# A change to a kernel

A Trainium2 kernel in raw Bass. Each change is traced through the code before it is run; then its result is given, and at the end why.

## The inputs

From the reference program:

~~~python
D_MODEL = 1024
BATCH = 1
SEQ = 256
DEPTH = 1
DEC_BATCH = 8
DEC_SEQ = 1
PAST_LEN = 2048
PAGE_SIZE = 128
C_CONF = D_MODEL
CONF_GROUPS = 16
K_CONF = 31
D_INNER = D_MODEL
SSM_HEAD_DIM = 64
N_SSM_HEADS = D_INNER // SSM_HEAD_DIM
N_SSM_GROUPS = 4
D_STATE = 128
K_SSM = 4
CHUNK = 128
CONV_DIM = D_INNER + 2 * N_SSM_GROUPS * D_STATE
D_MIX = C_CONF + D_INNER
IN_COLS = 2 * C_CONF + D_INNER + CONV_DIM + N_SSM_HEADS
N_EXPERT_GROUPS = 4
EXPERTS_PER_GROUP = 4
N_EXPERTS = N_EXPERT_GROUPS * EXPERTS_PER_GROUP
TOP_K = 2
D_FF_EXPERT = D_MODEL // 2
PLE_DIM = 256
EPS = 1e-6
kernel_name = 'hybrid_conv_ssd_hmoe_step'
~~~

The reference program's inputs, by name, type and shape:

~~~text
x_prompt: float32 [1, 256, 1024]
x_sample: float32 [8, 1, 1024]
p_prompt: float32 [1, 1, 256, 256]
p_sample: float32 [1, 8, 1, 256]
state_conf_conv: float32 [1, 8, 30, 1024]
state_ssm_conv: float32 [1, 8, 3, 2048]
state_ssm: float32 [1, 8, 16, 64, 128]
g_mix: float32 [1, 1024]
w_in: float32 [1, 1024, 5136]
conf_dw_w: float32 [1, 31, 1024]
conf_dw_b: float32 [1, 1024]
conf_ln_g: float32 [1, 1024]
conf_ln_b: float32 [1, 1024]
ssm_conv_w: float32 [1, 4, 2048]
ssm_conv_b: float32 [1, 2048]
dt_bias: float32 [1, 16]
a_log: float32 [1, 16]
d_skip: float32 [1, 16]
ssm_norm_g: float32 [1, 1024]
w_out: float32 [1, 2048, 1024]
g_ffn: float32 [1, 1024]
w_rg: float32 [1, 1024, 4]
b_rg: float32 [1, 4]
w_re: float32 [1, 1024, 16]
b_re: float32 [1, 16]
w_gate_e: float32 [1, 16, 1024, 512]
w_up_e: float32 [1, 16, 1024, 512]
w_down_e: float32 [1, 16, 512, 1024]
g_ple: float32 [1, 1024]
w_ple_gate: float32 [1, 1024, 1024]
w_ple: float32 [1, 256, 1024]
g_final: float32 [1024]
~~~

## The kernel

This version passes the check below. Parts that the changes do not touch are left out, as marked.

~~~python
from contextlib import ExitStack
import numpy as np
import concourse.bass as bass
from concourse import mybir
ALU = mybir.AluOpType
ACT = mybir.ActivationFunctionType
AX = mybir.AxisListType
F32 = mybir.dt.float32
I32 = mybir.dt.int32
P = 128
D = 1024
KD = D // P
NPR = 256
NSM = 8
T = NPR + NSM
KC = 31
KS = 4
NH = 16
HD = 64
NG = 4
NX = 16
Q = 128
NE = 16
CAP = 64
MAXQ = -(-T // CAP)
PAIRS = NE // 2
FF = 512
EPS = 1e-6
SLOT = 2048
MIXR = 4
MOER = 12
# ... lines 32 to 41 stand in the diff
_at = 0
for _n, _w in (("g_mix", 8), ("conv_b", 8), ("ln_g", 8), ("ln_b", 8), ("ssm_g", 8), ("g_ffn", 8), ("g_ple", 8),
# ... lines 44 to 46 left out
NPRM = _at
def build(nc, xT, pT, w_in, w_dt, w_out, w_moe, w_router, b_router, w_pleg, w_ple, params, hparams,
          conf_s, ssm_s, state_s, yT, conf_p_out, ssm_p_out, h_p_out, conf_s_out, ssm_s_out, h_s_out):
    with ExitStack() as ctx:
        def sb(name, shape, dt=F32):
            return ctx.enter_context(nc.sbuf_tensor(name, shape, dt))
        def sem(name):
            return ctx.enter_context(nc.semaphore(name))
        ring = sb("ring", [P, MOER, SLOT])
        h = sb("h", [P, KD, T])
        u = sb("u", [P, KD, T])
        prm = sb("prm", [P, NPRM])
        ident = sb("ident", [P, P])
        mean_k = sb("mean_k", [P, P])
# ... lines 61 to 66 stand in the diff
        xraw_s = sb("xraw_s", [P, NX, KS, NSM])
        xbc = sb("xbc", [P, NX, T])
        btok = sb("btok", [P, 2, NG, P])
        hst = sb("hst", [P, D])
        cbm = sb("cbm", [P, 2, NG, P])
        mexp = sb("mexp", [P, 2, 4, P])
# ... lines 73 to 79 stand in the diff
        htok = sb("htok", [P, 6, NH])
        chd = sb("chd", [P, KD, 16])
        dtx = sb("dtx", [P, KD, NSM])
        wdt = sb("wdt", [P, KD, NH])
        scratch = ring[:, MIXR:MOER, :].rearrange("p a b -> p (a b)")
# ... lines 85 to 90 stand in the diff
        xdt = x0[:, 0:2 * D].rearrange("p (c n) -> p c n", c=2)
        xdec = x0[:, 2 * D:4 * D].rearrange("p (c n) -> p c n", c=2)
        a0 = xbc[:, :, :].rearrange("p a b -> p (a b)")
# ... lines 94 to 105 left out
        before = c0[:, 896:1024]
# ... lines 107 to 117 left out
        tot = r0[:, 510:526]
# ... lines 119 to 128 stand in the diff
        SC = [7, 2]
        def par(name, i=0, n=None):
            a, w = PRM[name]
            return prm[:, a + i:a + i + (1 if n is None else n)]
        in_x, in_prm, in_h, in_dt, in_cs, in_ss, in_st, in_wr, in_p = [sem("in_" + n) for n in
            ("x", "prm", "hparams", "wdt", "conf_s", "ssm_s", "state", "router", "ple")]
        consts = sem("consts")
        mix_loaded = [sem(f"mix_loaded{i}") for i in range(MIXR)]
        sq_ready = sem("sq_ready")
        stat_ready = sem("stat_ready")
        rs_ready = sem("rs_ready")
        u_ready = sem("u_ready")
        proj_ready = sem("proj_ready")
        proj_evac = sem("proj_evac")
        glu_ready = sem("glu_ready")
# ... lines 144 to 147 left out
        conv_done = sem("conv_done")
        conv_s_done = sem("conv_s_done")
        xconv_done = sem("xconv_done")
        xbc_ready = sem("xbc_ready")
        ln_mean = sem("ln_mean")
        ln_xc = sem("ln_xc")
        ln_sq = sem("ln_sq")
        ln_var = sem("ln_var")
        ln_rs = sem("ln_rs")
        ln_n = sem("ln_n")
        a_out_ready = sem("a_out_ready")
# ... lines 159 to 170 left out
        dif_ready = sem("dif_ready")
        exp_ready = sem("exp_ready")
        ea_ready = sem("ea_ready")
# ... lines 174 to 177 left out
        y_ready = sem("y_ready")
        hp_done = sem("hp_done")
# ... lines 180 to 186 left out
        y_s_ready = sem("y_s_ready")
        ycat_ready = sem("ycat_ready")
        gsq_ready = sem("gsq_ready")
# ... lines 190 to 195 stand in the diff
            ("conf_p", "ssm_p", "h_p", "conf_s", "ssm_s", "h_s", "y")]
        log_psum = sem("log_psum")
        utok_psum = sem("utok_psum")
        utok_ready = sem("utok_ready")
        r_dve = sem("r_dve")
        r_act = sem("r_act")
        assigned = sem("assigned")
        pos_psum = sem("pos_psum")
# ... lines 204 to 217 left out
        ytok_ready = sem("ytok_ready")
# ... lines 219 to 224 stand in the diff
        gate_psum = sem("gate_psum")
        gate_sig = sem("gate_sig")
        gate_mul = sem("gate_mul")
        h_ple = sem("h_ple")
        yo_ready = sem("yo_ready")
        block = ctx.enter_context(nc.Block())
        @block.sync
        def _(sp):
# ... lines 233 to 240 stand in the diff
                src = w_in[n] if n < NWIN else w_out[n - NWIN]
                sp.dma_start(ring[:, n % MIXR, :], src).then_inc(mix_loaded[n % MIXR], 16)
            last_user = {n % MIXR: n for n in range(NWIN + NWOUT)}
            for j in range(MOER):
                s = MOE_SLOT[j]
# ... lines 246 to 252 stand in the diff
                    sp.wait_ge(snew_ready, KD)
                else:
                    sp.wait_ge(out_h_s, 16 * KD)
                    sp.wait_ge(y_s_ready, KD)
                sp.dma_start(ring[:, s, :], w_moe[0, j]).then_inc(moe_loaded[j], 16)
# ... lines 258 to 261 left out
            sp.wait_ge(routes, 1)
            end = sp.value_load(nsteps[0:1, 0:1], min_val=PAIRS, max_val=PAIRS * MAXQ)
            with sp.If(end > PAIRS):
                with sp.Fori(PAIRS, end, PAIRS) as first:
                    with sp.Fori(0, PAIRS) as pair:
# ... lines 267 to 276 stand in the diff
        def _(pool):
# ... lines 278 to 290 left out
            pool.dma_start(glu_s[:, :, 0:KC - 1, :], conf_s).then_inc(in_cs, 16)
            pool.dma_start(xraw_s[:, :, 0:KS - 1, :], ssm_s).then_inc(in_ss, 16)
            pool.dma_start(state, state_s).then_inc(in_st, 16)
            def new_states(i):
                pool.wait_ge(outer_ready, i + 1)
# ... lines 296 to 308 stand in the diff
                    pool.dma_start(ssm_s_out, xraw_s[:, :, 1:, :]).then_inc(out_ssm_s, 16)
# ... lines 310 to 312 left out
            pool.wait_ge(glu_ready, KD)
            pool.dma_start(conf_p_out, glu[:, :, NPR:]).then_inc(out_conf_p, 16)
            pool.dma_start(conf_s_out, glu_s[:, :, 1:, :]).then_inc(out_conf_s, 16)
            for i in range(2, KD):
# ... lines 317 to 326 stand in the diff
            g.iota(iota_s, [[1, P]], base=0, channel_multiplier=0, allow_small_or_imprecise_dtypes=True)
            g.iota(iota4, [[1, 4]], base=0, channel_multiplier=0, allow_small_or_imprecise_dtypes=True)\
                .then_inc(pool_self, 1)
# ... lines 330 to 338 stand in the diff
            n_self = [0]
            def link(ins):
# ... lines 341 to 359 stand in the diff
            act.wait_ge(dt_act, 1)
            a.activation(hs[:, 1, :], hs[:, 0, :], ACT.Abs).then_inc(dt_act, 1)
            act.wait_ge(dt_act, 2)
            a.activation(hs[:, 1, :], hs[:, 1, :], ACT.Exp, scale=-1.0).then_inc(dt_act, 1)
            a.activation(hp[:, 1:2], hp[:, 1:2], ACT.Exp).then_inc(dt_act, 1)
            def evacuate(s):
                kind, i = W_IN_ORDER[s]
                if kind == "g" and i >= 2:
                    act.wait_ge(glu_ready, i - 1)
                for q in range(2):
                    n = 2 * s + q
                    bank = n % 4 if s < NEARLY else n % 2
                    act.wait_ge(proj_ready, n + 1)
                    if kind == "g":
                        ins = a.activation(asg[:, q, i % 2, :], ps[:, bank, 0:T], ACT.Sigmoid if q else ACT.Copy)
                    elif kind == "x":
                        a.activation(xraw[:, 2 * i + q, KS - 1:], ps[:, bank, 0:NPR], ACT.Copy)
                        ins = a.activation(xraw_s[:, 2 * i + q, KS - 1, :], ps[:, bank, NPR:T], ACT.Copy)
# ... lines 378 to 386 stand in the diff
                        a.activation(hs[:, 4, c * Q:(c + 1) * Q], hs[:, 3, c * Q:(c + 1) * Q], ACT.Exp, scale=-1.0,
                                     bias=hs[:, 3, (c + 1) * Q - 1:(c + 1) * Q])
                    a.activation(hs[:, 4, NPR:T], hs[:, 5, NPR:T], ACT.Exp).then_inc(dt_act, 1)
            def exp_of(i):
                act.wait_ge(dif_ready, i + 1)
# ... lines 392 to 397 left out
            def decode(i):
# ... lines 399 to 406 left out
                for b in range(NSM):
                    ins = a.activation(outer[:, i % 2, b, :], ps[:, 2 + b // 4, (b % 4) * P:(b % 4 + 1) * P], ACT.Copy,
                                       scale=dtx[:, i, b:b + 1])
                ins.then_inc(outer_ready, 1)
            def keep_c(gr):
                act.wait_ge(cbc_psum, gr + 1)
                if gr >= 2:
                    act.wait_ge(y_s_ready, 2 * gr - 2)
# ... lines 415 to 421 stand in the diff
            act.wait_ge(xconv_done, NX // 2 + 1)
            a.activation(xbc[:, :, NPR:T], xbc[:, :, NPR:T], ACT.Silu).then_inc(xbc_ready, 1)
# ... lines 424 to 428 left out
            for i in range(2 * NG):
# ... lines 430 to 436 left out
                else:
# ... lines 438 to 458 stand in the diff
            a.activation(e2, t1, ACT.Exp).then_inc(r_act, 1)
            for t in range(2):
# ... lines 461 to 471 stand in the diff
                act.wait_ge(xg_psum, step + 1)
                a.activation(xg.rearrange("p (b c) n -> p b (c n)", b=2), ps[:, 5:7, :], ACT.Copy).then_inc(xg_ready, 1)
                act.wait_ge(hidt_psum, step)
                a.activation(hidt, ps[:, 2, :].rearrange("p (k n) -> p k n", k=4), ACT.Copy).then_inc(hidt_ready, 1)
# ... lines 476 to 493 stand in the diff
            tr = nc.tensor.transpose
            def mean_of(x, bank, w, n0=0, n=KD):
# ... lines 496 to 504 stand in the diff
                ins = mm(ps[0:NH, 7, 0:T], wdt[:, k, :], u[:, k, :], start=(k == 0), stop=(k == KD - 1))
            ins.then_inc(dt_ready, 1)
            def project(s):
                pe.wait_ge(mix_loaded[s % MIXR], 16 * (s // MIXR + 1))
                wv = ring[:, s % MIXR, :].rearrange("p (k n) -> p k n", k=KD)
# ... lines 510 to 516 stand in the diff
                    ins.then_inc(proj_ready, 1)
            def spread(i):
                c, gr = divmod(i, NG)
# ... lines 520 to 549 left out
            def spread_rows(m, gr, out_sem):
                if m == 12:
                    pe.wait_ge(outer_ready, 2 * gr + 2)
                elif gr:
                    pe.wait_ge(cbc_ready, gr)
# ... lines 555 to 557 left out
                for b in range(NSM):
# ... lines 559 to 565 stand in the diff
                for c in range(2):
# ... lines 567 to 597 left out
            for i in range(2 * NG):
# ... lines 599 to 603 left out
                else:
# ... lines 605 to 636 stand in the diff
# ... lines 637 to 656 left out
            def gather():
                for c in range(KD):
                    for t, (_, tn) in enumerate(TOK):
# ... lines 660 to 665 stand in the diff
            pe.wait_ge(routes, 1)
            end = pe.value_load(nsteps[0:1, 1:2], min_val=PAIRS + 1, max_val=PAIRS * MAXQ + 1)
# ... lines 668 to 673 stand in the diff
# ... lines 674 to 711 left out
# ... lines 712 to 738 stand in the diff
            n_self = [0]
            def link(ins):
                n_self[0] += 1
                ins.then_inc(dve_self, 1)
                dve.wait_ge(dve_self, n_self[0])
            def mark(ins):
# ... lines 745 to 757 stand in the diff
# ... lines 758 to 791 left out
            def decode_conv(j):
                dve.wait_ge(glu_ready, j + 1)
                pr = prod[:, 0:KC * NSM].rearrange("p (k b) -> p k b", k=KC)
                link(v.tensor_tensor(pr, glu_s[:, j], cw[:, j * KC:(j + 1) * KC].unsqueeze(2).to_broadcast([P, KC, NSM]),
                                     ALU.mult))
                link(v.tensor_reduce(cat[:, j, NPR:T], pr.rearrange("p k b -> p b k"), AX.X, ALU.add))
                v.tensor_scalar(cat[:, j, NPR:T], cat[:, j, NPR:T], par("conv_b", j), None, ALU.add)\
                    .then_inc(conv_s_done, 1)
# ... lines 800 to 818 left out
            def conv(j, k0, k1):
# ... lines 820 to 830 stand in the diff
                    if k < 2:
                        ins = v.tensor_scalar(acc, src, w, None if q else par("conv_b", j), ALU.mult,
                                              *(() if q else (ALU.add,)))
                    else:
                        dve.wait_ge(dve_self, at_tap[q])
                        ins = v.scalar_tensor_tensor(out=acc, in0=src, scalar=w, in1=acc, op0=ALU.mult, op1=ALU.add)
                    at_tap[q] = mark(ins)
# ... lines 838 to 851 stand in the diff
            v.tensor_tensor(hs[:, E, 0:NPR], hs[:, DT, 0:NPR], hs[:, DEC, 0:NPR], ALU.mult).then_inc(hrow_ready, 1)
# ... lines 853 to 908 left out
            def decode(i):
# ... lines 910 to 919 left out
                v.scalar_tensor_tensor(out=cat[:, 8 + i, NPR:T], in0=xbc[:, i, NPR:T], scalar=par("d_skip", i),
                                       in1=cat[:, 8 + i, NPR:T], op0=ALU.mult, op1=ALU.add).then_inc(y_s_ready, 1)
            dve.wait_ge(xbc_ready, NX // 2 + 1)
# ... lines 923 to 964 stand in the diff
# ... lines 965 to 1021 left out
            link(v.tensor_scalar(nr, mc, float(CAP), None, ALU.is_gt))
# ... lines 1023 to 1028 stand in the diff
                    ins = v.tensor_scalar(sel[:, t, :], iota_s, gs1[:, t, :], None, ALU.is_equal)
# ... lines 1030 to 1035 left out
            dve.wait_ge(m_out_ready, KD)
            link(make_sel())
            add_sel().then_inc(sel_ready, 1)
            dve.wait_ge(utok_psum, 3)
            v.tensor_copy(utok[0:NSM, 2, :].rearrange("p (b n) -> p b n", b=2), ps[0:NSM, 4:6, :])\
                .then_inc(utok_ready, 1)
            dve.sem_inc(sc_added[0], 1)
            dve.sem_inc(sc_added[1], 1)
            dve.sem_inc(selt_ready, 1)
            dve.wait_ge(routes, 1)
            end = dve.value_load(nsteps[0:1, 1:2], min_val=PAIRS + 1, max_val=PAIRS * MAXQ + 1)
            steps = dve.value_load(nsteps[0:1, 0:1], min_val=PAIRS, max_val=PAIRS * MAXQ)
            with dve.Fori(1, end) as step:
# ... lines 1049 to 1066 left out
                for c in range(KD):
                    dve.wait_ge(sc_psum[c % 2], 4 * step - 3 + c // 2)
                    v.tensor_tensor(h[:, c, :], h[:, c, :], ps[:, SC[c % 2], 0:T], ALU.add).then_inc(sc_added[c % 2], 1)
            dve.wait_ge(sc_added[0], 4 * steps + 1)
            dve.wait_ge(sc_added[1], 4 * steps + 1)
# ... lines 1072 to 1080 stand in the diff
    f = lambda a: np.asarray(a)
# ... lines 1082 to 1084 left out
    def slots(w, k, n):
        w = f(w)
        return w.reshape(k, P, w.shape[1] // n, n).transpose(2, 1, 0, 3).reshape(-1, P, k * n)
# ... lines 1088 to 1095 left out
    prm = [col(x["g_mix"], 8), col(x["conf_dw_b"], 8), col(x["conf_ln_g"], 8), col(x["conf_ln_b"], 8),
           col(x["ssm_norm_g"], 8), col(x["g_ffn"], 8), col(x["g_ple"], 8), col(x["g_final"], 8),
           col(np.repeat(f(x["d_skip"])[0], HD), 8), col(x["ssm_conv_b"], 16),
           feat(f(x["conf_dw_w"])[0], 8).reshape(P, -1), feat(f(x["ssm_conv_w"])[0], 16).reshape(P, -1)]
    rows = lambda a, b: np.concatenate([f(a).reshape(NPR, -1), f(b).reshape(NSM, -1)], axis=0)
    ar = {
        "xT": feat(rows(x["x_prompt"], x["x_sample"]), KD),
# ... lines 1103 to 1114 stand in the diff
        "ssm_s": feat(f(x["state_ssm_conv"])[0].transpose(1, 0, 2), NX),
# ... lines 1116 to 1144 left out
~~~

## The check

Each version is built for the chip and then run in the instruction-level simulator with its race detector on. The run must end, and the outputs must be finite and agree with the reference within bounds. A version can fail by a data race, a semaphore race, a deadlock, NaN or inf, wrong values, a read of memory that it has not written, or a refusal by the build. The simulator fills memory that was never written with NaN and refuses most reads of bytes that still belong to an earlier tile.

## Change 1, to the kernel above

~~~diff
--- before.py
+++ after.py
@@ -32,10 +32,11 @@
 NWIN = 20
 NWOUT = 8
 MOE_SLOT = [8, 4, 5, 6, 7, 9, 10, 11, 0, 1, 2, 3]
-W_IN_ORDER = [(kind, i) for g in range(4) for kind, i in (("g", g), ("x", 2 * g), ("x", 2 * g + 1))] + \
-             [("g", g) for g in range(4, 8)] + [("z", i) for i in range(4)]
-NEARLY = 12
+W_IN_ORDER = [(c[0], int(c[1])) for c in "g0 x0 x1 g1 x2 x3 g2 g3 x4 x5 g4 x6 x7 g5 g6 g7 z0 z1 z2 z3".split()]
+NEARLY = 13
 SLOT_AFTER = {0: 14, 2: 15, 4: 16, 5: 17, 6: 18, 7: 19}
+POOL_CONV = 2
+NORM_BANK = [None, 4, 0, 4, 4]
 AT = {ki: n for n, ki in enumerate(W_IN_ORDER)}
 TOK = [(0, 128), (128, 128), (256, 8)]
 PRM = {}
@@ -61,6 +62,7 @@
         mean_g = sb("mean_g", [P, P])
         causal = sb("causal", [P, P])[:, :]
         eps = sb("eps", [P, 1])
+        warm = sb("warm", [P, 12])
         glu = sb("glu", [P, KD, KC - 1 + NPR])
         cat = sb("cat", [P, 2 * KD, T])
         xraw = sb("xraw", [P, NX, KS - 1 + NPR])
@@ -73,7 +75,6 @@
         ea = sb("ea", [P, 4, P])
         prod = sb("prod", [P, 256])
         asg = sb("asg", [P, 2, 2, T])
-        lnv = asg[:, :, :, :].rearrange("p a b n -> p (a b) n")
         cdec = sb("cdec", [P, 4])
         hp = sb("hp", [NH, 2])
         hs = sb("hs", [NH, 6, T])
@@ -85,6 +86,8 @@
         state = scratch[:, 0:8192].rearrange("p (j b n) -> p j b n", j=KD, b=NSM)
         outer = scratch[:, 8192:10240].rearrange("p (q b n) -> p q b n", q=2, b=NSM)
         glu_s = scratch[:, 10240:12224].rearrange("p (j k b) -> p j k b", j=KD, k=KC)
+        part = outer[:, :, :, :].rearrange("p q b n -> p q (b n)")
+        part_sum = scratch[:, 14336:14336 + 4 * NPR]
         zs = scratch[:, 12224:12224 + KD * T].rearrange("p (j n) -> p j n", j=KD)
         cbc = scratch[:, 14336:16384].rearrange("p (q b n) -> p q b n", q=2, b=NSM)
         x0 = xraw[:, :, :].rearrange("p a b -> p (a b)")
@@ -119,10 +122,13 @@
         mc = r0[:, 526:527]
         nr = r0[:, 527:528]
         iota4 = r0[:, 528:532]
-        nsteps = sb("nsteps", [P, 2], I32)
-        pt = cat[:, 8:10, :]
-        sg = cat[:, 10:12, :]
+        nsteps = sb("nsteps", [P, 3], I32)
+        pt = btok[:, :, :, :].rearrange("p c g n -> p (c g n)")[:, 0:2 * T].rearrange("p (k n) -> p k n", k=2)
+        w_ple_k = [hst[:, :], cbm[:, :, :, :].rearrange("p c g n -> p (c g n)")]
+        pw = cat[:, 8:16, :]
+        sg = a0[:, 0:4 * T].rearrange("p (q n) -> p q n", q=4)
         yo = cat[:, 0:8, :]
+        sq2 = x0[:, 0:KD * T].rearrange("p (j n) -> p j n", j=KD)
         ps = ctx.enter_context(nc.psum_tensor("ps", [P, 8, 512], F32))
         XT = [2, 3, 5, 6]
         BC = [4, 7]
@@ -190,6 +196,7 @@
         gstat = sem("gstat")
         grs = sem("grs")
         m_out_ready = sem("m_out_ready")
+        out_used = sem("out_used")
         o_psum = sem("o_psum")
         o_added = sem("o_added")
         out_conf_p, out_ssm_p, out_h_p, out_conf_s, out_ssm_s, out_h_s, out_y = [sem("out_" + n) for n in
@@ -219,6 +226,13 @@
         sc_psum = [sem(f"sc_psum{q}") for q in range(2)]
         sc_added = [sem(f"sc_added{q}") for q in range(2)]
         selw_parts = sem("selw_parts")
+        part_ready = sem("part_ready")
+        part_used = sem("part_used")
+        pconv_done = sem("pconv_done")
+        g_root = sem("g_root")
+        ln_root = sem("ln_root")
+        pw_psum = sem("pw_psum")
+        pw_ready = sem("pw_ready")
         gs_moved = sem("gs_moved")
         sel_half = sem("sel_half")
         ple_loaded = sem("ple_loaded")
@@ -233,8 +247,12 @@
             def read(n):
                 if n < NWIN:
                     sp.wait_ge(proj_ready, 2 * n + 2)
+                elif n < NWIN + NWOUT // 2:
+                    sp.wait_ge(out_used, n - NWIN + 1)
                 else:
-                    sp.wait_ge(o_psum, n - NWIN + 1)
+                    sp.wait_ge(o_psum, 2 * (n - NWIN - NWOUT // 2) + 2)
+            for i in range(2):
+                sp.dma_start(h[:, 4 * i:4 * i + 4, :], xT[:, 4 * i:4 * i + 4, :]).then_inc(in_x, 16)
             for n in range(NWIN + NWOUT):
                 if n >= MIXR:
                     read(n - MIXR)
@@ -246,7 +264,7 @@
                 if s < MIXR:
                     read(last_user[s])
                 elif s >= 9:
-                    sp.wait_ge(ycat_ready, 1)
+                    sp.wait_ge(ycat_ready, NG)
                     sp.wait_ge(out_conf_s, 16)
                     sp.wait_ge(y_s_ready, KD)
                 elif s == 8:
@@ -267,10 +285,13 @@
                         for j in range(MOER):
                             sp.wait_ge(moe_used[j], first + pair)
                             sp.dma_start(ring[:, MOE_SLOT[j], :], w_moe[pair, j]).then_inc(moe_loaded[j], 16)
-            for i in range(5):
+            for i in range(4):
                 sp.wait_ge(moe_used[i], end)
-                sp.dma_start(ring[:, MOE_SLOT[i], :], w_pleg[i] if i < 4 else w_ple).then_inc(ple_loaded, 16)
-            sp.wait_ge(out_y, 16 * KD)
+                sp.dma_start(ring[:, MOE_SLOT[i], :], w_pleg[i]).then_inc(ple_loaded, 16)
+            for j in range(0, KD, 2):
+                sp.wait_ge(yo_ready, j + 2)
+                sp.dma_start(yT[:, j:j + 2], yo[:, j:j + 2]).then_inc(out_y, 16)
+            sp.wait_ge(out_y, 16 * KD // 2)
             for s, n in ((out_conf_p, 1), (out_ssm_p, 1), (out_h_p, 1), (out_conf_s, 1), (out_ssm_s, 1), (out_h_s, KD)):
                 sp.wait_ge(s, 16 * n)
         @block.gpsimd
@@ -296,13 +317,30 @@
                 g.tensor_tensor(state[:, i], state[:, i], outer[:, i % 2], ALU.add).then_inc(snew_ready, 1)
                 pool.wait_ge(snew_ready, i + 1)
                 pool.dma_start(h_s_out[:, i], state[:, i]).then_inc(out_h_s, 16)
+            def add_part(q):
+                n = min(4, KC - 4 * q) * NPR
+                pool.wait_ge(part_ready, q + 1)
+                if q > 1:
+                    pool.wait_ge(part_used, q - 1)
+                g.tensor_tensor(part_sum[:, 0:n], part_sum[:, 0:n], part[:, q % 2, 0:n], ALU.add).then_inc(part_used, 1)
             pool.wait_ge(in_cs, 16)
             for j in range(KD):
                 pool.wait_ge(proj_evac, 2 * AT["g", j] + 2)
                 g.tensor_tensor(glu[:, j, KC - 1:], asg[:, 0, j % 2, 0:NPR], asg[:, 1, j % 2, 0:NPR], ALU.mult)
                 g.tensor_tensor(glu_s[:, j, KC - 1, :], asg[:, 0, j % 2, NPR:T], asg[:, 1, j % 2, NPR:T],
                                 ALU.mult).then_inc(glu_ready, 1)
-                if j == 3:
+                if j == POOL_CONV:
+                    for q in range(1, 4):
+                        add_part(q)
+                if j == POOL_CONV + 1:
+                    for q in range(4, 8):
+                        add_part(q)
+                    for n in (2 * NPR, NPR):
+                        pool.wait_ge(part_used, 7 + (n == NPR))
+                        out = part_sum[:, 0:n] if n > NPR else cat[:, POOL_CONV, 0:NPR]
+                        g.tensor_tensor(out, part_sum[:, 0:n], part_sum[:, n:2 * n], ALU.add)\
+                            .then_inc(part_used if n > NPR else pconv_done, 1)
+                if j == 4:
                     pool.wait_ge(proj_evac, 2 * NEARLY)
                     pool.dma_start(ssm_p_out, xraw[:, :, NPR:]).then_inc(out_ssm_p, 16)
                     pool.wait_ge(in_ss, 16)
@@ -317,10 +355,14 @@
                 new_states(i)
             pool.wait_ge(hp_done, NG)
             pool.dma_start(h_p_out, hst[:, :]).then_inc(out_h_p, 16)
-            pool.wait_ge(m_out_ready, KD)
+            pool.wait_ge(ln_n, 4)
             pool.wait_ge(out_conf_p, 16)
             pool.dma_start(wr, w_router).then_inc(in_wr, 16)
             pool.dma_start(br, b_router).then_inc(in_wr, 16)
+            pool.wait_ge(out_h_p, 16)
+            pool.dma_start(pt, pT).then_inc(in_p, 16)
+            for k in range(2):
+                pool.dma_start(w_ple_k[k], w_ple[k]).then_inc(in_p, 16)
             g.memset(ones, 1.0)
             g.memset(before, 1.0)
             g.memset(r0[:, 0:528], 0.0)
@@ -330,9 +372,6 @@
             pool.wait_ge(pool_self, 2)
             g.affine_select(out=before, in_=before, compare_op=ALU.is_gt, fill=0.0, base=0,
                             pattern=[[1, P]], channel_multiplier=-1).then_inc(consts, 1)
-            for j in range(KD):
-                pool.wait_ge(yo_ready, j + 1)
-                pool.dma_start(yT[:, j], yo[:, j]).then_inc(out_y, 16)
         @block.scalar
         def _(act):
             a = nc.scalar
@@ -341,19 +380,25 @@
                 n_self[0] += 1
                 ins.then_inc(act_self, 1)
                 act.wait_ge(act_self, n_self[0])
-            act.dma_start(h[:, :, :], xT).then_inc(in_x, 16)
             act.dma_start(prm[:, :], params).then_inc(in_prm, 16)
             act.dma_start(wdt[:, :, :], w_dt).then_inc(in_dt, 16)
             act.dma_start(hp[:, :], hparams).then_inc(in_h, 16)
-            act.wait_ge(in_x, 16)
-            a.activation(cat[:, 0:8, :], h[:, :, :], ACT.Square).then_inc(sq_ready, 1)
-            def inv_root(i, bank, wait_sem, out_sem, n=1):
-                act.wait_ge(wait_sem, i)
-                act.wait_ge(consts, 1)
-                link(a.activation(lnv[:, 0:n, :], ps[:, bank:bank + n, 0:T], ACT.Ln, bias=eps[:, 0:1]))
-                a.activation(ps[:, bank:bank + n, 0:T], lnv[:, 0:n, :], ACT.Exp, scale=-0.5).then_inc(out_sem, 1)
-                act.wait_ge(out_sem, i)
-            inv_root(1, 4, stat_ready, rs_ready)
+            n_warm = [0]
+            def load_table(func):
+                a.activation(warm[:, n_warm[0]:n_warm[0] + 1], eps[:, 0:1], func)
+                n_warm[0] += 1
+            def square(i, c, out):
+                a.activation(out[:, c, :], h[:, c, :], ACT.Square).then_inc(sq_ready, 1)
+            def root(i):
+                act.wait_ge(stat_ready, i)
+                o = ps[:, NORM_BANK[i], 0:T]
+                a.activation(o, o, ACT.Sqrt, bias=eps[:, 0:1]).then_inc(rs_ready, 1)
+            act.wait_ge(consts, 1)
+            load_table(ACT.Sqrt)
+            for c in range(KD):
+                act.wait_ge(in_x, 16 * (c // 4 + 1))
+                square(1, c, cat)
+            root(1)
             act.wait_ge(dt_ready, 1)
             act.wait_ge(in_h, 16)
             a.activation(hs[:, 0, :], ps[0:NH, 7, 0:T], ACT.Identity, bias=hp[:, 0:1]).then_inc(dt_act, 1)
@@ -378,9 +423,26 @@
                     else:
                         ins = a.activation(zs[:, 2 * i + q, :], ps[:, bank, 0:T], ACT.Silu)
                     ins.then_inc(proj_evac, 1)
+            def products(q):
+                act.wait_ge(glu_ready, POOL_CONV + 1)
+                act.wait_ge(in_prm, 16)
+                if q >= 3:
+                    act.wait_ge(part_used, q - 2)
+                for k in range(4 * q, min(4 * q + 4, KC)):
+                    dst = part[:, q % 2] if q else part_sum
+                    src, w = glu[:, POOL_CONV, k:k + NPR], par("conv_w", POOL_CONV * KC + k)
+                    out = dst[:, (k - 4 * q) * NPR:(k - 4 * q + 1) * NPR]
+                    if k == 0:
+                        ins = a.activation(out, src, ACT.Identity, scale=w, bias=par("conv_b", POOL_CONV))
+                    else:
+                        ins = a.activation(out, src, ACT.Copy, scale=w)
+                ins.then_inc(part_ready, 1)
             act.wait_ge(pool_self, 1)
+            batches = {6: (0,), 7: (1, 2), 8: (3, 4), 9: (5, 6), 10: (7,)}
             for s in range(NEARLY):
                 evacuate(s)
+                for q in batches.get(s, ()):
+                    products(q)
                 if s == 5:
                     act.wait_ge(dt_dve, 1)
                     for c in range(2):
@@ -415,7 +477,6 @@
                 a.activation(cbc[:, gr % 2].rearrange("p (a b) n -> p a (b n)", a=2), ps[:, 2:4, :], ACT.Copy)\
                     .then_inc(cbc_ready, 1)
             evacuate(NEARLY)
-            evacuate(NEARLY + 1)
             for m in range(0, NX, 2):
                 act.wait_ge(xconv_done, m // 2 + 1)
                 a.activation(xbc[:, m:m + 2, 0:NPR], xbc[:, m:m + 2, 0:NPR], ACT.Silu).then_inc(xbc_ready, 1)
@@ -438,21 +499,31 @@
                     keep_c(i // 2)
                 if i in SLOT_AFTER:
                     evacuate(SLOT_AFTER[i])
+            load_table(ACT.Sqrt)
+            for gr in range(NG):
+                act.wait_ge(ycat_ready, gr + 1)
+                a.activation(u[:, 2 * gr:2 * gr + 2, :], cat[:, 8 + 2 * gr:10 + 2 * gr, :], ACT.Square)\
+                    .then_inc(gsq_ready, 1)
+            for gr in range(NG):
+                act.wait_ge(gstat, gr + 1)
+                o = ps[:, 3 + gr, 0:T]
+                a.activation(o, o, ACT.Sqrt, bias=eps[:, 0:1]).then_inc(g_root, 1)
             act.wait_ge(ln_xc, 1)
             act.wait_ge(out_conf_p, 16)
             a.activation(glu[:, :, 0:T], cat[:, 0:8, :], ACT.Square).then_inc(ln_sq, 1)
-            inv_root(1, 2, ln_var, ln_rs)
-            act.wait_ge(ln_n, 1)
+            act.wait_ge(ln_var, 1)
+            a.activation(ps[:, 7, 0:T], ps[:, 7, 0:T], ACT.Sqrt, bias=eps[:, 0:1]).then_inc(ln_root, 1)
+            load_table(ACT.Silu)
             for j in range(KD):
+                act.wait_ge(ln_n, j // 2 + 1)
                 a.activation(cat[:, j, :], cat[:, j, :], ACT.Silu, scale=par("ln_g", j), bias=par("ln_b", j))\
                     .then_inc(a_out_ready, 1)
-            act.wait_ge(ycat_ready, 1)
-            a.activation(u[:, :, :], cat[:, 8:16, :], ACT.Square).then_inc(gsq_ready, 1)
-            inv_root(1, 0, gstat, grs, n=NG)
-            act.wait_ge(o_added, KD)
-            a.activation(cat[:, 0:8, :], h[:, :, :], ACT.Square).then_inc(sq_ready, 1)
-            inv_root(2, 4, stat_ready, rs_ready)
-            act.dma_start(pt, pT).then_inc(in_p, 16)
+            load_table(ACT.Sqrt)
+            for c in range(KD):
+                act.wait_ge(o_added, c + 1)
+                square(2, c, sq2)
+            root(2)
+            load_table(ACT.Exp)
             act.wait_ge(r_dve, 1)
             a.activation(gexp, gd, ACT.Exp).then_inc(r_act, 1)
             act.wait_ge(r_dve, 2)
@@ -461,11 +532,15 @@
                 act.wait_ge(utok_psum, t + 1)
                 a.activation(utok[:, t, :].rearrange("p (b n) -> p b n", b=2), ps[:, 2 * t:2 * t + 2, :], ACT.Copy)\
                     .then_inc(utok_ready, 1)
+            for j in range(KD):
+                act.wait_ge(pw_psum, j + 1)
+                a.activation(pw[:, j, :], ps[:, 7 * (j % 2), 0:T], ACT.Copy).then_inc(pw_ready, 1)
+            load_table(ACT.Silu)
             act.wait_ge(xg_psum, 1)
             a.activation(xg.rearrange("p (b c) n -> p b (c n)", b=2), ps[:, 5:7, :], ACT.Copy).then_inc(xg_ready, 1)
             act.wait_ge(routes, 1)
             end = act.value_load(nsteps[0:1, 1:2], min_val=PAIRS + 1, max_val=PAIRS * MAXQ + 1)
-            steps = act.value_load(nsteps[0:1, 0:1], min_val=PAIRS, max_val=PAIRS * MAXQ)
+            before_last = act.value_load(nsteps[0:1, 2:3], min_val=4 * PAIRS - 2, max_val=4 * PAIRS * MAXQ - 2)
             with act.Fori(1, end) as step:
                 act.wait_ge(gate_done, step)
                 a.activation(silu_e, ps[:, 0, :], ACT.Silu).then_inc(silu_ready, 1)
@@ -476,18 +551,26 @@
                 act.wait_ge(down_done, step)
                 a.activation(ysb.rearrange("p (b c) n -> p b (c n)", b=2), ps[:, 3:5, :], ACT.Copy)\
                     .then_inc(ytok_ready, 1)
-            act.wait_ge(sc_added[0], 4 * steps + 1)
-            act.wait_ge(sc_added[1], 4 * steps + 1)
-            a.activation(cat[:, 0:8, :], h[:, :, :], ACT.Square).then_inc(sq_ready, 1)
-            inv_root(3, 4, stat_ready, rs_ready)
+            load_table(ACT.Sqrt)
+            for c in range(KD):
+                act.wait_ge(sc_added[c % 2], before_last + c // 2)
+                square(3, c, cat)
+            root(3)
+            load_table(ACT.Sigmoid)
             for j in range(KD):
                 act.wait_ge(gate_psum, j + 1)
-                if j >= 2:
-                    act.wait_ge(h_ple, j - 1)
-                a.activation(sg[:, j % 2, :], ps[:, j % 2, 0:T], ACT.Sigmoid).then_inc(gate_sig, 1)
+                if j >= 4:
+                    act.wait_ge(gate_mul, j - 3)
+                    act.wait_ge(h_ple, j - 3)
+                a.activation(sg[:, j % 4, :], ps[:, j % 4, 0:T], ACT.Sigmoid).then_inc(gate_sig, 1)
+                if j == KD - 1:
+                    load_table(ACT.Sqrt)
+                if j:
+                    act.wait_ge(h_ple, j)
+                    square(4, j - 1, cat)
             act.wait_ge(h_ple, KD)
-            a.activation(cat[:, 0:8, :], h[:, :, :], ACT.Square).then_inc(sq_ready, 1)
-            inv_root(4, 4, stat_ready, rs_ready)
+            square(4, KD - 1, cat)
+            root(4)
         @block.tensor
         def _(pe):
             mm = nc.tensor.matmul
@@ -496,9 +579,14 @@
                 for k in range(n):
                     ins = mm(ps[:, bank, 0:T], w[:, :], x[:, n0 + k, 0:T], start=(k == 0), stop=(k == n - 1))
                 return ins
+            def mean_square(i, x, c):
+                pe.wait_ge(sq_ready, KD * (i - 1) + c + 1)
+                ins = mm(ps[:, NORM_BANK[i], 0:T], mean_k[:, :], x[:, c, :], start=(c == 0), stop=(c == KD - 1))
+                if c == KD - 1:
+                    ins.then_inc(stat_ready, 1)
             pe.wait_ge(consts, 1)
-            pe.wait_ge(sq_ready, 1)
-            mean_of(cat, 4, mean_k).then_inc(stat_ready, 1)
+            for c in range(KD):
+                mean_square(1, cat, c)
             pe.wait_ge(in_dt, 16)
             for k in range(KD):
                 pe.wait_ge(u_ready, k + 1)
@@ -510,7 +598,7 @@
                 for q in range(2):
                     n = 2 * s + q
                     if n >= 4:
-                        pe.wait_ge(proj_evac, n - 3 if s <= NEARLY else n - 1)
+                        pe.wait_ge(proj_evac, n - 3 if s < NEARLY else n - 1)
                     for k in range(KD):
                         ins = mm(ps[:, n % (4 if s < NEARLY else 2), 0:T], wv[:, k, q * P:(q + 1) * P], u[:, k, :],
                                  start=(k == 0), stop=(k == KD - 1))
@@ -559,7 +647,7 @@
                     ins = mm(ps[:, 2 + b // 4, (b % 4) * P:(b % 4 + 1) * P],
                              xbc[:, m + gr, NPR + b:NPR + b + 1].to_broadcast([P, P]), ident[:, :], start=True, stop=True)
                 ins.then_inc(out_sem, 1)
-            for s in range(NEARLY + 2):
+            for s in range(NEARLY + 1):
                 project(s)
             pe.wait_ge(hrow_ready, 1)
             for v, row in enumerate((2, 1, 0)):
@@ -605,32 +693,43 @@
                     spread_rows(12, i // 2, cbc_psum)
                 if i in SLOT_AFTER:
                     project(SLOT_AFTER[i])
-            pe.wait_ge(conv_done, KD)
+            pe.wait_ge(conv_done, KD - 1)
+            pe.wait_ge(pconv_done, 1)
             pe.wait_ge(conv_s_done, KD)
+            pe.wait_ge(ea_ready, NG)
+            pe.wait_ge(dif_ready, 2 * NG)
+            mean_of(cat, 7, mean_k).then_inc(ln_mean, 1)
             pe.wait_ge(cbc_ready, NG)
-            mean_of(cat, 2, mean_k).then_inc(ln_mean, 1)
-            pe.wait_ge(ln_sq, 1)
-            mean_of(glu, 2, mean_k).then_inc(ln_var, 1)
-            pe.wait_ge(gsq_ready, 1)
-            pe.wait_ge(ln_n, 1)
+            pe.wait_ge(y_ready, 2 * NG)
+            pe.wait_ge(hp_done, NG)
+            for gr in range(NG):
+                pe.wait_ge(gsq_ready, gr + 1)
+                mean_of(u, 3 + gr, mean_g, n0=2 * gr, n=2).then_inc(gstat, 1)
+            def w_out_half(n, hf):
+                s = NWIN + 4 * hf + n // 2
+                pe.wait_ge(mix_loaded[s % MIXR], 16 * (s // MIXR + 1))
+                wv = ring[:, s % MIXR, :].rearrange("p (k n) -> p k n", k=KD)
+                for k in range(KD):
+                    if n == 0:
+                        pe.wait_ge(a_out_ready if hf else m_out_ready, k + 1)
+                    ins = mm(ps[:, n, 0:T], wv[:, k, (n % 2) * P:(n % 2 + 1) * P], cat[:, 8 * (1 - hf) + k, :],
+                             start=(hf == 0 and k == 0), stop=(hf == 1 and k == KD - 1))
+                    if k == KD - 1 and n % 2 and hf == 0:
+                        ins.then_inc(out_used, 1)
+                return ins
             pe.wait_ge(proj_evac, 2 * NWIN)
-            for gr in range(NG):
-                ins = mean_of(u, gr, mean_g, n0=2 * gr, n=2)
-            ins.then_inc(gstat, 1)
             for n in range(KD):
-                s = NWIN + n
-                pe.wait_ge(mix_loaded[s % MIXR], 16 * (s // MIXR + 1))
-                if n == 0:
-                    pe.wait_ge(a_out_ready, KD)
-                    pe.wait_ge(m_out_ready, KD)
-                if n >= 4:
-                    pe.wait_ge(o_added, n - 3)
-                wv = ring[:, s % MIXR, :].rearrange("p (k n) -> p k n", k=16)
-                for k in range(16):
-                    ins = mm(ps[:, 4 + n % 4, 0:T], wv[:, k, :], cat[:, k, :], start=(k == 0), stop=(k == 15))
-                ins.then_inc(o_psum, 1)
-            pe.wait_ge(sq_ready, 2)
-            mean_of(cat, 4, mean_k).then_inc(stat_ready, 1)
+                if n == KD - 1:
+                    pe.wait_ge(ln_n, 4)
+                w_out_half(n, 0)
+                if n == 2:
+                    pe.wait_ge(ln_sq, 1)
+                    mean_of(glu, 7, mean_k).then_inc(ln_var, 1)
+            for n in range(KD + 2):
+                if n < KD:
+                    w_out_half(n, 1).then_inc(o_psum, 1)
+                if n >= 2:
+                    mean_square(2, sq2, n - 2)
             pe.wait_ge(in_wr, 32)
             pe.wait_ge(u_ready, 2 * KD)
             for t, (t0, tn) in enumerate(TOK):
@@ -660,6 +759,16 @@
                         ins = mm(ps[:, 5 + c // 4, (c % 4) * P:(c % 4 + 1) * P], utok[0:tn, t, c * P:(c + 1) * P],
                                  sel[0:tn, t, :], start=(t == 0), stop=(t == 2))
                 ins.then_inc(xg_psum, 1)
+            pe.wait_ge(in_p, 16 * 3)
+            pe.wait_ge(assigned, 1)
+            pe.wait_ge(utok_ready, 1)
+            for j in range(KD):
+                if j >= 2:
+                    pe.wait_ge(pw_ready, j - 1)
+                for k in range(2):
+                    ins = mm(ps[:, 7 * (j % 2), 0:T], w_ple_k[k][:, j * P:(j + 1) * P], pt[:, k, :], start=(k == 0),
+                             stop=(k == 1))
+                ins.then_inc(pw_psum, 1)
             pe.wait_ge(utok_ready, 3)
             pe.wait_ge(sel_ready, 1)
             gather()
@@ -668,6 +777,7 @@
             steps = pe.value_load(nsteps[0:1, 0:1], min_val=PAIRS, max_val=PAIRS * MAXQ)
             with pe.Fori(1, end) as step:
                 pe.wait_ge(xg_ready, step)
+                pe.wait_ge(pw_ready, KD)
                 pe.wait_ge(selt_ready, step)
                 for gu in range(2):
                     for hf in range(2):
@@ -712,27 +822,24 @@
                 for c in range(KD):
                     pe.wait_ge(sc_added[c % 2], 4 * step - 3 + c // 2)
                     mm(ps[:, SC[c % 2], 0:T], ysb[:, c, :], selt, start=True, stop=True).then_inc(sc_psum[c % 2], 1)
-            pe.wait_ge(sq_ready, 3)
             pe.wait_ge(ytok_ready, steps)
-            mean_of(cat, 4, mean_k).then_inc(stat_ready, 1)
-            pe.wait_ge(ple_loaded, 16 * 5)
-            pe.wait_ge(in_p, 16)
+            for c in range(KD):
+                mean_square(3, cat, c)
             pe.wait_ge(sc_added[1], 4 * steps + 1)
-            wp = ring[:, MOE_SLOT[4], :].rearrange("p (k n) -> p k n", k=2)
             for j in range(KD):
-                if j >= 2:
-                    pe.wait_ge(gate_mul, j - 1)
-                for k in range(2):
-                    mm(ps[:, 2 + j % 2, 0:T], wp[:, k, j * P:(j + 1) * P], pt[:, k, :], start=(k == 0), stop=(k == 1))
-                if j == 0:
-                    pe.wait_ge(u_ready, 3 * KD)
+                pe.wait_ge(ple_loaded, 16 * (j // 2 + 1))
+                if j >= 4:
+                    pe.wait_ge(gate_sig, j - 3)
                 wv = ring[:, MOE_SLOT[j // 2], :].rearrange("p (k n) -> p k n", k=KD)
                 for k in range(KD):
-                    ins = mm(ps[:, j % 2, 0:T], wv[:, k, (j % 2) * P:(j % 2 + 1) * P], u[:, k, :],
+                    pe.wait_ge(u_ready, 2 * KD + k + 1)
+                    ins = mm(ps[:, j % 4, 0:T], wv[:, k, (j % 2) * P:(j % 2 + 1) * P], u[:, k, :],
                              start=(k == 0), stop=(k == KD - 1))
                 ins.then_inc(gate_psum, 1)
-            pe.wait_ge(sq_ready, 4)
-            mean_of(cat, 4, mean_k).then_inc(stat_ready, 1)
+                if j >= 3:
+                    mean_square(4, cat, j - 3)
+            for c in range(KD - 3, KD):
+                mean_square(4, cat, c)
         @block.vector
         def _(dve):
             v = nc.vector
@@ -745,13 +852,15 @@
                 n_self[0] += 1
                 ins.then_inc(dve_self, 1)
                 return n_self[0]
-            def normed(out, gain, i, out_sem, wait=True):
+            def normed(out, gain, i, out_sem):
+                rs = ps[:, NORM_BANK[i], 0:T]
                 dve.wait_ge(rs_ready, i)
+                link(v.reciprocal(rs, rs))
                 for j in range(KD):
-                    v.scalar_tensor_tensor(out=out[:, j, :], in0=h[:, j, :], scalar=par(gain, j), in1=ps[:, 4, 0:T],
+                    v.scalar_tensor_tensor(out=out[:, j, :], in0=h[:, j, :], scalar=par(gain, j), in1=rs,
                                            op0=ALU.mult, op1=ALU.mult).then_inc(out_sem, 1)
             dve.wait_ge(in_prm, 16)
-            dve.wait_ge(in_x, 16)
+            dve.wait_ge(in_x, 32)
             normed(u, "g_mix", 1, u_ready)
             X, E, DT, ACS, DEC, A = range(6)
             dve.wait_ge(dt_act, 4)
@@ -820,11 +929,11 @@
                 if k0 == 0:
                     dve.wait_ge(glu_ready, j + 1)
                     if j:
-                        dve.wait_ge(conv_done, j)
+                        dve.wait_ge(conv_done, j - (j > POOL_CONV))
                     if j > 4:
                         dve.wait_ge(conv_s_done, j)
-                    if j > 5:
-                        dve.wait_ge(y_s_ready, 2 * (j - 5))
+                    if j > 6:
+                        dve.wait_ge(y_s_ready, 2 * (j - 6))
                 for k in range(k0, k1):
                     src, w, q = glu[:, j, k:k + NPR], par("conv_w", j * KC + k), k % 2
                     acc = prod[:, :] if q else cat[:, j, 0:NPR]
@@ -838,14 +947,14 @@
                 if k1 == KC:
                     dve.wait_ge(dve_self, at_tap[0])
                     v.tensor_tensor(cat[:, j, 0:NPR], cat[:, j, 0:NPR], prod[:, :], ALU.add).then_inc(conv_done, 1)
-            for q in range(4):
-                conv(q, 0, KC)
+            for q, j in enumerate((0, 1, 3, 4)):
+                conv(j, 0, KC)
                 conv_x(4 * q)
                 conv_x(4 * q + 2)
             dve.wait_ge(conv_done, 4)
             decode_conv_x()
             dve.wait_ge(xconv_done, 9)
-            for j in range(4):
+            for j in range(5):
                 decode_conv(j)
                 dve.wait_ge(conv_s_done, j + 1)
             dve.wait_ge(dt_act, 5)
@@ -923,42 +1032,54 @@
             v.tensor_tensor(dtx[:, :, :], xbc[:, 0:KD, NPR:T], chd[:, :, 0:8], ALU.mult).then_inc(dtx_ready, 1)
             difference(0)
             for i in range(2 * NG):
-                j = 4 + i // 2
+                j = 5 + i // 2
                 cuts = [0, 8, 16] if i % 2 == 0 else [16, 24, KC]
                 if i == NG:
                     dve.wait_ge(st_ready, NG)
                 if i + 1 < 2 * NG:
                     difference(i + 1)
-                conv(j, cuts[0], cuts[1])
+                if j < KD:
+                    conv(j, cuts[0], cuts[1])
                 spread_done(i)
-                conv(j, cuts[1], cuts[2])
+                if j < KD:
+                    conv(j, cuts[1], cuts[2])
                 take(i)
                 if i % 2:
-                    dve.wait_ge(conv_done, j + 1)
-                    decode_conv(j)
+                    if j < KD:
+                        dve.wait_ge(conv_done, j)
+                        decode_conv(j)
                     if i >= 3:
-                        dve.wait_ge(conv_s_done, j + 1)
+                        dve.wait_ge(conv_s_done, min(j + 1, KD))
                         decode(i - 3)
                         decode(i - 2)
+            def gate_y(gr):
+                dve.wait_ge(y_s_ready, 2 * gr + 2)
+                v.tensor_tensor(cat[:, 8 + 2 * gr:10 + 2 * gr, :], cat[:, 8 + 2 * gr:10 + 2 * gr, :],
+                                zs[:, 2 * gr:2 * gr + 2, :], ALU.mult).then_inc(ycat_ready, 1)
+            dve.wait_ge(proj_evac, 2 * NWIN)
+            dve.wait_ge(y_ready, 2 * NG)
+            for gr in range(3):
+                gate_y(gr)
             decode(6)
             decode(7)
-            dve.wait_ge(y_s_ready, KD)
+            gate_y(3)
             dve.wait_ge(ln_mean, 1)
             v.tensor_tensor(cat[:, 0:8, :], cat[:, 0:8, :],
-                            ps[:, 2, 0:T].unsqueeze(1).to_broadcast([P, KD, T]), ALU.subtract).then_inc(ln_xc, 1)
-            dve.wait_ge(proj_evac, 2 * NWIN)
-            v.tensor_tensor(cat[:, 8:16, :], cat[:, 8:16, :], zs, ALU.mult).then_inc(ycat_ready, 1)
-            dve.wait_ge(ln_rs, 1)
-            v.tensor_tensor(cat[:, 0:8, :], cat[:, 0:8, :],
-                            ps[:, 2, 0:T].unsqueeze(1).to_broadcast([P, KD, T]), ALU.mult).then_inc(ln_n, 1)
-            dve.wait_ge(ycat_ready, 1)
-            dve.wait_ge(grs, 1)
-            for j in range(KD):
-                v.scalar_tensor_tensor(out=cat[:, 8 + j, :], in0=cat[:, 8 + j, :], scalar=par("ssm_g", j),
-                                       in1=ps[:, j // 2, 0:T], op0=ALU.mult, op1=ALU.mult).then_inc(m_out_ready, 1)
+                            ps[:, 7, 0:T].unsqueeze(1).to_broadcast([P, KD, T]), ALU.subtract).then_inc(ln_xc, 1)
+            for gr in range(NG):
+                dve.wait_ge(g_root, gr + 1)
+                link(v.reciprocal(ps[:, 3 + gr, 0:T], ps[:, 3 + gr, 0:T]))
+                for j in (2 * gr, 2 * gr + 1):
+                    v.scalar_tensor_tensor(out=cat[:, 8 + j, :], in0=cat[:, 8 + j, :], scalar=par("ssm_g", j),
+                                           in1=ps[:, 3 + gr, 0:T], op0=ALU.mult, op1=ALU.mult).then_inc(m_out_ready, 1)
+            dve.wait_ge(ln_root, 1)
+            link(v.reciprocal(ps[:, 7, 0:T], ps[:, 7, 0:T]))
+            for j in range(0, KD, 2):
+                v.tensor_tensor(cat[:, j:j + 2, :], cat[:, j:j + 2, :],
+                                ps[:, 7, 0:T].unsqueeze(1).to_broadcast([P, 2, T]), ALU.mult).then_inc(ln_n, 1)
             for n in range(KD):
                 dve.wait_ge(o_psum, n + 1)
-                v.tensor_tensor(h[:, n, :], h[:, n, :], ps[:, 4 + n % 4, 0:T], ALU.add).then_inc(o_added, 1)
+                v.tensor_tensor(h[:, n, :], h[:, n, :], ps[:, n, 0:T], ALU.add).then_inc(o_added, 1)
             dve.wait_ge(o_added, KD)
             normed(u, "g_ffn", 2, u_ready)
             dve.wait_ge(consts, 2)
@@ -1023,6 +1144,7 @@
             for r in range(2, MAXQ):
                 link(v.scalar_tensor_tensor(out=nr, in0=mc, scalar=float(CAP * r), in1=nr, op0=ALU.is_gt, op1=ALU.add))
             v.tensor_scalar(nsteps[:, 0:1], nr, float(PAIRS), float(PAIRS), ALU.mult, ALU.add)
+            v.tensor_scalar(nsteps[:, 2:3], nr, 4.0 * PAIRS, 4.0 * PAIRS - 2, ALU.mult, ALU.add)
             v.tensor_scalar(nsteps[:, 1:2], nr, float(PAIRS), float(PAIRS + 1), ALU.mult, ALU.add).then_inc(routes, 1)
             def make_sel():
                 for t in range(3):
@@ -1072,9 +1194,9 @@
             normed(u, "g_ple", 3, u_ready)
             for j in range(KD):
                 dve.wait_ge(gate_sig, j + 1)
-                v.tensor_tensor(sg[:, j % 2, :], sg[:, j % 2, :], ps[:, 2 + j % 2, 0:T], ALU.mult).then_inc(gate_mul, 1)
+                v.tensor_tensor(sg[:, j % 4, :], sg[:, j % 4, :], pw[:, j, :], ALU.mult).then_inc(gate_mul, 1)
                 dve.wait_ge(gate_mul, j + 1)
-                v.tensor_tensor(h[:, j, :], h[:, j, :], sg[:, j % 2, :], ALU.add).then_inc(h_ple, 1)
+                v.tensor_tensor(h[:, j, :], h[:, j, :], sg[:, j % 4, :], ALU.add).then_inc(h_ple, 1)
             dve.wait_ge(h_ple, KD)
             normed(yo, "g_final", 4, yo_ready)
 def _layout(x):
@@ -1103,12 +1225,12 @@
         "pT": feat(rows(x["p_prompt"], x["p_sample"]), 2),
         "w_in": slots(np.concatenate([by_kind[kind][:, i] for kind, i in W_IN_ORDER], axis=1), KD, 256),
         "w_dt": f(dt).reshape(KD, P, NH).transpose(1, 0, 2),
-        "w_out": slots(f(x["w_out"])[0], 16, P),
+        "w_out": np.concatenate([slots(f(x["w_out"])[0][half], KD, 256) for half in (slice(D, None), slice(0, D))]),
         "w_moe": np.concatenate([gu, down], axis=1),
         "w_router": np.concatenate([f(x["w_rg"])[0], f(x["w_re"])[0]], axis=1).reshape(KD, P, 20).transpose(1, 0, 2),
         "b_router": np.broadcast_to(np.concatenate([f(x["b_rg"])[0], f(x["b_re"])[0]]), (P, 20)),
         "w_pleg": slots(f(x["w_ple_gate"])[0], KD, 256),
-        "w_ple": slots(f(x["w_ple"])[0], 2, D)[0],
+        "w_ple": f(x["w_ple"])[0].reshape(2, P, D),
         "params": np.concatenate(prm, axis=1),
         "hparams": np.stack([f(x["dt_bias"])[0], f(x["a_log"])[0]], axis=1),
         "conf_s": feat(f(x["state_conf_conv"])[0].transpose(1, 0, 2), KD),
~~~

### Trace

1. The hunks, in order.
- Constants: new `W_IN_ORDER` (g0 x0 x1 g1 x2 x3 g2 g3 x4 x5 g4 x6 x7 g5 g6 g7 z0..z3), `NEARLY = 13`, `POOL_CONV = 2`, `NORM_BANK`.
- Buffers: adds `warm`, drops `lnv`; `part` lies over `outer`, `part_sum` over `cbc`; `nsteps` gains a column; `pt`, `w_ple_k`, `pw`, `sg`, `sq2` are new views. New semaphores are added.
- Sync: `h` is loaded by two DMAs on `in_x`; `w_out` waits are changed; `ycat_ready` waits for NG; `ple_loaded` has four DMAs; yT goes out in four.
- Pool: `add_part` and a tree sum into `cat[:, 2]`; moved loads on `in_p`.
- ACT: Sqrt roots, per-chunk squares, `products`, `pw` evacuation, new gate loop.
- PE: per-chunk `mean_square`, `w_out` in two halves over eight banks, early PLE product, new gate loop.
- DVE: reciprocals, conv order 0, 1, 3, 4, split gating, `nsteps[:, 2:3]`.
- Host layout: `w_out` and `w_ple` reshaped.

2. The x load. Sync runs `for i in range(2): sp.dma_start(h[:, 4 * i:4 * i + 4, :], ...).then_inc(in_x, 16)` with no wait between the two. ACT runs `act.wait_ge(in_x, 16 * (c // 4 + 1))`, so c=0..3 wait for 16 and c=4..7 for 32. Which increments can make 16? The Trainium skill's DMA page says each participating SDMA engine posts its own +1 as its share lands, and that completion is not FIFO per issuing engine. Both transfers have 128 partitions outermost, so k=16 each. Nine +1s of the first and seven of the second make 16 while seven engines of the first half have not landed. The page warns of this case and asks for one semaphore per in-flight transfer. `square(1, 0, cat)` then reads `h[:, 0, :]`. The only lines before it are `act.wait_ge(consts, 1)` and `load_table`, which do not concern x. The earlier version had one DMA and one wait for 16, so this is new. The suspicion stands: a wait that different increments can meet. DVE's `wait_ge(in_x, 32)` is a full total and is sound.

3. The PLE loads. Four DMAs share `ple_loaded`, each behind `sp.wait_ge(moe_used[i], end)`. The PE waits `16 * (j // 2 + 1)`, that is 16, 32, 48, 64. Does a wait on Sync keep them apart? `moe_used` tells of matmuls and not of the previous load, so loads 0 and 1 can be in flight together. The thresholds 16, 32 and 48 have the same fault; the old `16 * 5` was a full total. `in_p` is awaited at 48 of 48 and `out_y` at 64 of 64, so those are sound. `mix_loaded` and `moe_loaded` have one semaphore per slot and reload only after a read.

4. The Pool convolution. `products(0)` follows `evacuate(6)`: g2, `proj_evac` 14, which is 2*6+2 for Pool j=2. `add_part(1)` needs `part_ready` 2. `products(3)` waits `part_used` 1, which `add_part(1)` gives; `products(7)` waits 5, given by `add_part(5)` after glu j=3. The last batch has taps 28..30, 768 columns. The tree waits at 7 and 8, then incs `pconv_done`. ACT's `evacuate(10)` needs only `glu_ready` 3, so there is no cycle here.

5. Overlaps of `part`. Could `decode(0)` overwrite `outer` while Pool still adds? `evacuate(14)`, after i=0, is g6 and waits `glu_ready` 5, which Pool gives at j=4, after the tree; that covers only what ACT issues behind it. The exact place of ACT's first decode is among the left-out lines.

6. DVE counts. Seven convolutions remain, so PE's `conv_done` KD-1 fits. For j=3 the wait is 2, for j=5 it is 4; after conv(5), `wait_ge(conv_done, 5)` is met. conv(7) at i=4 waits `y_s_ready` 2, which decode(0) and decode(1) give at i=3. It also waits `glu_ready` 8; lines 310 to 312 of the Pool queue are not printed, so the place of `new_states(0)` stays open.

7. PSUM in the output projection. Banks 3..6 hold the group roots; `w_out_half(0, 0)` waits up to `m_out_ready` 8 before half 3 reaches bank 3. Bank 7 is protected by `pe.wait_ge(ln_n, 4)` at n=7. Bank 0 is reused by `mean_square(2, sq2, 0)` only after `sq_ready` 9, which needs `o_added` 1. All close.

8. The tail. Final `sc_added` is 4*steps+1; after chunk pair m of the last step it is 4*steps-2+m, and `nsteps[:, 2:3]` is 32*nr+30 = 4*steps-2. The two agree. Gate banks 0..3 are reused after `gate_sig` j-3, and norm 4 writes bank 4 only after `u_ready` 24. `warm` takes nine visible columns of 12.

9. The views `pt` and `w_ple_k` lie on `btok`, `hst`, `cbm`; Pool waits `ln_n` 4 and `out_h_p`. What `c0` and `r0` alias is left out, so no claim is made.

10. Weighing. The earliest fault is the `in_x` wait for 16 with two DMAs in flight on one semaphore; the same pattern on `ple_loaded` comes later. No line orders either. The structure is present on every schedule, and a race detector should report it as a semaphore race before any value is compared. A data race on `h` would be the same event under another name. The forecast is a semaphore race.

Verdict before the run: it fails with a semaphore race (chance of passing: 10 in 100).

### Result

The version failed with a semaphore race.

~~~text
SemaphoreRace: Activation (I-474) waits for semaphore $100 in_x >= 16, which can be met by SP (I-52) (incremented it to 16) and also by SP (I-53) (incremented it to 32): on hardware the wait may pass after either.
~~~

## Trying a fix

Steps 2 and 3 found this. The message's Activation wait `in_x >= 16` is `square`'s guard; SP I-52 and I-53 are the two `h` loads, unordered. Each load needs its own count: a second x semaphore, and the four idle `mix_loaded` semaphores for the `ple_loaded` loads.

~~~diff
--- before.py
+++ after.py
@@ -236,5 +236,5 @@
         gs_moved = sem("gs_moved")
         sel_half = sem("sel_half")
-        ple_loaded = sem("ple_loaded")
+        in_halves = [in_x, sem("in_x1")]
         gate_psum = sem("gate_psum")
         gate_sig = sem("gate_sig")
@@ -253,5 +253,5 @@
                     sp.wait_ge(o_psum, 2 * (n - NWIN - NWOUT // 2) + 2)
             for i in range(2):
-                sp.dma_start(h[:, 4 * i:4 * i + 4, :], xT[:, 4 * i:4 * i + 4, :]).then_inc(in_x, 16)
+                sp.dma_start(h[:, 4 * i:4 * i + 4, :], xT[:, 4 * i:4 * i + 4, :]).then_inc(in_halves[i], 16)
             for n in range(NWIN + NWOUT):
                 if n >= MIXR:
@@ -288,5 +288,5 @@
             for i in range(4):
                 sp.wait_ge(moe_used[i], end)
-                sp.dma_start(ring[:, MOE_SLOT[i], :], w_pleg[i]).then_inc(ple_loaded, 16)
+                sp.dma_start(ring[:, MOE_SLOT[i], :], w_pleg[i]).then_inc(mix_loaded[i], 16)
             for j in range(0, KD, 2):
                 sp.wait_ge(yo_ready, j + 2)
@@ -397,5 +397,5 @@
             load_table(ACT.Sqrt)
             for c in range(KD):
-                act.wait_ge(in_x, 16 * (c // 4 + 1))
+                act.wait_ge(in_halves[c // 4], 16)
                 square(1, c, cat)
             root(1)
@@ -828,5 +828,5 @@
             pe.wait_ge(sc_added[1], 4 * steps + 1)
             for j in range(KD):
-                pe.wait_ge(ple_loaded, 16 * (j // 2 + 1))
+                pe.wait_ge(mix_loaded[j // 2], 16 * ((NWIN + NWOUT) // MIXR + 1))
                 if j >= 4:
                     pe.wait_ge(gate_sig, j - 3)
@@ -861,5 +861,6 @@
                                            op0=ALU.mult, op1=ALU.mult).then_inc(out_sem, 1)
             dve.wait_ge(in_prm, 16)
-            dve.wait_ge(in_x, 32)
+            for i in range(2):
+                dve.wait_ge(in_halves[i], 16)
             normed(u, "g_mix", 1, u_ready)
             X, E, DT, ACS, DEC, A = range(6)
~~~

Each x half now has one load and one wait for 16. The 28 mixing loads leave 16 * 7 = 112 on each `mix_loaded` semaphore; one gate load makes 128, the new PE wait, and it is issued after `moe_used` reached `end`. The number of semaphores stays the same. The remaining risk is a fault hidden so far, above all in the Pool convolution, the reused PSUM banks or the aliased PLE views, parts of which rest on left-out lines. Chance of passing: 77 in 100.

The patched version failed with a semaphore race.

~~~text
SemaphoreRace: DVE (I-3581) increments semaphore 182:utok_ready from 2 to 3 and is not ordered after PE (I-1999)'s wait for it >= 1, which can be met by Activation (I-921) (incremented it to 1) and also by this update: on hardware the wait may pass after either.
~~~

### A second try, on top of the first

The first try's fault on `in_x` is no longer reported; another shows, on `utok_ready`. Activation's loop over `t` copies banks 0 to 3 to `utok` and raises the count to 1 and 2; DVE's copy of banks 4 and 5 raises it to 3. Change 1 put `pe.wait_ge(utok_ready, 1)` before the PLE product, which reuses bank 0. The older PE wait was for the full 3. DVE's copy waits only for `utok_psum` 3, so its increment is ordered neither after the PE's wait nor after Activation's first increment, and on hardware it could pass the PE while bank 0 is still read. The DVE must increment after Activation's two. A wait for 2 before its copy supplies that, keeps the total of 3 and leaves the PLE product early. No other printed wait of change 1 counts part of a semaphore shown to be raised by two engines.

~~~diff
--- before.py
+++ after.py
@@ -1161,4 +1161,5 @@
             add_sel().then_inc(sel_ready, 1)
             dve.wait_ge(utok_psum, 3)
+            dve.wait_ge(utok_ready, 2)
             v.tensor_copy(utok[0:NSM, 2, :].rearrange("p (b n) -> p b n", b=2), ps[0:NSM, 4:6, :])\
                 .then_inc(utok_ready, 1)
~~~

The DVE increment now follows both Activation increments, including the one that the PE's wait counts. No cycle shows in the printed lines: Activation's two copies need `utok_psum` 1 and 2 and the earlier `r_dve` steps, and not the PLE product or `sel_ready`. A later fault may still be hidden, such as a third use of bank 7 or of the aliased PLE views, since neighbouring lines are left out. Chance of passing: 77 in 100.

The patched version passed the check.

The run confirms that both races are gone; the patched version was not run on a chip. The last patch cures the second, with more order than needed. "The DVE must increment after Activation's two" is false: the PE's early wait counts one increment, so a DVE wait for 1 would do. The wait for 2 gives up the overlap of DVE's `utok` copy with Activation's second. The `mix_loaded` hunks were not tested alone. The first try's "one wait for 16" for each x half is also miscounted: ACT waits for 16 in each of the four `square` iterations of a half, and DVE waits for 16 once per half. Each of these waits is for the full total of its semaphore.

## Why change 1 failed

Two rules decide the case. By the Trainium skill's DMA page, up to 16 engines each post +1 and completion is not FIFO, so a partial count over two DMAs in flight on one semaphore does not show that the first has landed. Before the change, one `xT` DMA had its full 16 awaited by both ACT and DVE.

The second fault is between compute engines. For a wait for at least a count, an increment that it did not count is safe if it is ordered after the wait, or after the increments that the wait counted. DVE's `utok` copy was ordered after neither. Before the change the only printed PE wait on that semaphore was for the full total, which needs every increment whatever their order.

A chip would be exposed to the first as well: the skill page records stale reads from this pattern on trn2.

The trace in hindsight. The forecast was right. Step 2 decided it. Recounted, the other figures hold: 14 for `proj_evac`, 768 columns, seven convolutions, 4*steps-2 = 32*nr+30, nine visible `warm` columns. Step 2 has two slips that do not touch the verdict: three `act.dma_start` lines for other tensors also stand before the square, and the earlier version had two waits for 16 on its one DMA, ACT's and DVE's.

Step 3 named the same pattern on `ple_loaded`. No message reported it; the first try mended it together with `in_x`, so no run shows it alone. The trace missed `pe.wait_ge(utok_ready, 1)`, a partial wait on a semaphore that ACT and DVE both increment; the second run reported it. Steps 5, 6 and 9 left doubts to left-out lines; the patched version changes none of the lines that those steps discuss, and it passed.

To carry over. Check every wait below the full total of its semaphore. If two DMAs in flight, or two engines with no order between them, raise the same semaphore, a partial count does not say whose increment arrived.
